# A change to a kernel

A Trainium2 kernel in raw Bass. Each change is traced through the code before it is run; then its result is given, and at the end why.

## The inputs

From the reference program:

~~~python
D_MODEL = 2048
BATCH = 1
SEQ = 256
DEPTH = 1
CHUNK = 64
D_HGRN = D_MODEL // 2
HGRN_HEAD_DIM = 128
HGRN_HEADS = D_HGRN // HGRN_HEAD_DIM
D_POOL = D_MODEL - D_HGRN
POOL_WINDOWS = (2, 4, 8, 16)
N_POOL_GROUPS = len(POOL_WINDOWS)
POOL_GROUP_DIM = D_POOL // N_POOL_GROUPS
D_IN = 4 * D_HGRN + D_POOL
D_FF = 5632
RMS_EPS = 1e-6
kernel_name = "hymba_style_hgrn2_pool_macaron_block"
_drawn_inputs = setup_inputs
def setup_inputs(seed: int = 0) -> dict:
    key = jax.random.key(seed)
    ks = jax.random.split(key, 20)
    n = jax.random.normal
    def gain(k, d):
        return 1.0 + 0.02 * n(k, (DEPTH, d), jnp.float32)
    return {
        "x": n(ks[0], (BATCH, SEQ, D_MODEL), jnp.float32),
        "ffn1_pre_g": gain(ks[1], D_MODEL),
        "ffn1_w_gate": n(ks[2], (DEPTH, D_MODEL, D_FF), jnp.float32) * D_MODEL ** -0.5,
        "ffn1_w_up": n(ks[3], (DEPTH, D_MODEL, D_FF), jnp.float32) * D_MODEL ** -0.5,
        "ffn1_w_down": n(ks[4], (DEPTH, D_FF, D_MODEL), jnp.float32) * D_FF ** -0.5,
        "ffn1_post_g": gain(ks[5], D_MODEL),
        "mix_pre_g": gain(ks[6], D_MODEL),
        "w_in": n(ks[7], (DEPTH, D_MODEL, D_IN), jnp.float32) * D_MODEL ** -0.5,
        "hgrn_lb_logits": n(ks[8], (DEPTH + 1, D_HGRN), jnp.float32),
        "hgrn_g_norm": gain(ks[9], HGRN_HEAD_DIM),
        "w_pool": n(ks[10], (DEPTH, N_POOL_GROUPS, POOL_GROUP_DIM, POOL_GROUP_DIM), jnp.float32) * POOL_GROUP_DIM ** -0.5,
        "pool_scale": gain(ks[11], D_POOL),
        "w_out": n(ks[12], (DEPTH, D_MODEL, D_MODEL), jnp.float32) * D_MODEL ** -0.5,
        "mix_post_g": gain(ks[13], D_MODEL),
        "ffn2_pre_g": gain(ks[14], D_MODEL),
        "ffn2_w_gate": n(ks[15], (DEPTH, D_MODEL, D_FF), jnp.float32) * D_MODEL ** -0.5,
        "ffn2_w_up": n(ks[16], (DEPTH, D_MODEL, D_FF), jnp.float32) * D_MODEL ** -0.5,
        "ffn2_w_down": n(ks[17], (DEPTH, D_FF, D_MODEL), jnp.float32) * D_FF ** -0.5,
        "ffn2_post_g": gain(ks[18], D_MODEL),
    }
def setup_inputs(seed=0):
    import zlib
    import numpy as np
    out = dict(_drawn_inputs(seed))
    spreads = {}
    factors = {'ffn1_pre_g': 3.28,
     'ffn1_post_g': 4.731,
     'hgrn_g_norm': 24.148,
     'pool_scale': 18.369,
     'mix_post_g': 10.977,
     'ffn2_pre_g': 18.521,
     'ffn2_post_g': 35.168}
    for name, (base, spread) in spreads.items():
        noise = np.random.default_rng([zlib.crc32(name.encode()), seed]).standard_normal(out[name].shape)
        drawn = base * np.exp(spread * noise) if base else spread * noise
        out[name] = __import__('jax').numpy.asarray(drawn.astype(out[name].dtype))
    for name, factor in factors.items():
        out[name] = (out[name] * factor).astype(out[name].dtype)
    return out
~~~

## The kernel

This version passes the check below.

~~~python
import concourse.bass as bass
from concourse import mybir
from concourse.alu_op_type import AluOpType as ALU
from contextlib import ExitStack
P = 128
SEQ, D, FF = 256, 2048, 5632
TOK = SEQ // P
KC = D // P
FC = FF // P
NT = 512
FTILES = FF // NT
DN = D // NT
DH = D // 2
HEADS = DH // P
INTILES = 5 * DH // NT
WINDOWS = (2, 4, 8, 16)
WMAX = max(WINDOWS)
EPS = 1e-6
LEVELS = (1, 2, 4, 8, 16, 32, 64)
RAW = 4
RING = 4
AHEAD = RING - 1
U1 = 0
D1 = U1 + 16 * FTILES
IN = D1 + 2 * FC
OUT = IN + 8 * INTILES
U2 = OUT + 2 * KC
D2 = U2 + 16 * FTILES
END = D2 + 2 * FC
G_FFN1, G_MIX, G_FFN2, LB0, LB1, PSC = 0, 16, 32, 48, 56, 64
VROWS = 72
VEARLY = G_MIX
TB = (4, 5, 6)
JUNK = 7
def build(nc, x_d, g1pre_d, w1g_d, w1u_d, w1d_d, g1post_d, mixpre_d, win_d, lb_d, gnorm_d,
          wpool_d, psc_d, wout_d, mixpost_d, g2pre_d, w2g_d, w2u_d, w2d_d, g2post_d, out_d):
    f32 = mybir.dt.float32
    f32r = mybir.dt.float32r
    i32 = mybir.dt.int32
    ACT = mybir.ActivationFunctionType
    AX = mybir.AxisListType
    K = 1024
    base = (nc.sbuf_base + 63) // 64 * 64
    def at(name, kib, shape, dt=f32):
        return nc.alloc_sbuf_tensor_at(name, shape, dt, offset=base + int(kib * K))
    raw = at("raw", 0, [P, RAW, 2048])
    whi = at("whi", 32, [P, RING, 1024], f32r)
    wlo = at("wlo", 48, [P, RING, 1024], f32r)
    hT_hi = at("hT_hi", 64, [P, FC, SEQ], f32r)
    hT_lo = at("hT_lo", 108, [P, FC, SEQ], f32r)
    xT_hi = at("xT_hi", 152, [P, KC, SEQ], f32r)
    xT_lo = at("xT_lo", 168, [P, KC, SEQ], f32r)
    x = at("x", 184, [P, TOK, D])
    nat = at("nat", 200, [P, TOK, NT])
    ident = at("ident", 204, [P, P])
    vrow = at("vrow", 204.5, [P, P])
    vcol = at("vcol", 205, [P, VROWS])
    ss = at("ss", 205.5, [P, 6, TOK, DN])
    ms = at("ms", 205.75, [P, 6, TOK])
    rr = at("rr", 205.875, [P, 6, TOK])
    mhalf = at("mhalf", 206, [P, TOK * HEADS])
    lbt = at("lbt", 206.125, [P, 6, HEADS])
    hss = at("hss", 206.375, [P, TOK, HEADS])
    hms = at("hms", 206.5, [P, TOK, HEADS])
    hrr = at("hrr", 206.625, [P, TOK, HEADS])
    yg = at("yg", 152, [P, DN, TOK, NT])
    gpost = at("gpost", 168, [P, D])
    yT_hi = hT_hi
    yT_lo = hT_lo
    vrest = at("vrest", 64, [P, P])
    T = at("T", 64, [P, HEADS, SEQ])
    pooledT = at("pooledT", 64, [P, HEADS, SEQ])
    u_sb = at("u_sb", 72, [P, TOK, DH])
    qP = at("qP", 80, [P, HEADS, SEQ])
    osq = at("osq", 80, [P, TOK, DH])
    kR = at("kR", 88, [P, HEADS, SEQ])
    orn = at("orn", 88, [P, TOK, DH])
    v_sb = at("v_sb", 96, [P, TOK, DH])
    mask = at("mask", 104, [P, len(LEVELS), P])
    wp_sb = at("wp_sb", 108, [P, 8, 256])
    S = at("S", 124, [P, HEADS, 3 * P])
    sg = at("sg", 136, [P, TOK, DH])
    band = at("band", 144, [P, len(WINDOWS), SEQ + P])
    gn_sb = at("gn_sb", 150.5, [P, P])
    with ExitStack() as ctx:
        ps = [ctx.enter_context(nc.psum_tensor(f"ps{i}", [P, NT], f32)) for i in range(8)]
        def sem(name):
            return ctx.enter_context(nc.semaphore(name))
        raw_in = [sem(f"raw_in{i}") for i in range(RAW)]
        hi_ready, lo_ready = sem("hi_ready"), sem("lo_ready")
        w_used = sem("w_used")
        x_in = [sem(f"x_in{i}") for i in range(DN)]
        vec_in, vrest_in, gain_in, mixw_in = sem("vec_in"), sem("vrest_in"), sem("gain_in"), sem("mixw_in")
        ident_ok, consts_ok = sem("ident_ok"), sem("consts_ok")
        vcol_tr, vcol_ok = sem("vcol_tr"), sem("vcol_ok")
        silu_ok, h_ok = sem("silu_ok"), sem("h_ok")
        h_tr, h_hi, h_lo = sem("h_tr"), sem("h_hi"), sem("h_lo")
        y_done, y_free, y_sq = sem("y_done"), sem("y_free"), sem("y_sq")
        ms_ok, r_ok = sem("ms_ok"), sem("r_ok")
        xn_ok, x_sq = sem("xn_ok"), sem("x_sq")
        x_tr, x_hi, x_lo = sem("x_tr"), sem("x_hi"), sem("x_lo")
        dv, gp = sem("dv"), sem("gp")
        nat_ok, in_tr, in_ev, fk_ok = sem("nat_ok"), sem("in_tr"), sem("in_ev"), sem("fk_ok")
        lb_in, lb_exp = sem("lb_in"), sem("lb_exp")
        lev_ready, lev_done, s_last = sem("lev_ready"), sem("lev_done"), sem("s_last")
        o_done, o_sq, hms_ok, hr_ok, orn_ok = (sem(n) for n in ("o_done", "o_sq", "hms_ok", "hr_ok", "orn_ok"))
        pool_mm, pool_ev, wp_mm, yp_hi, yp_lo = (sem(n) for n in ("pool_mm", "pool_ev", "wp_mm", "yp_hi", "yp_lo"))
        yrec_ok, yr_tr, yr_hi, yr_lo = (sem(n) for n in ("yrec_ok", "yr_tr", "yr_hi", "yr_lo"))
        out_ok = sem("out_ok")
        block = ctx.enter_context(nc.Block())
        in_cols = [DH + NT * t for t in range(2)] + [NT * t for t in range(2)] + \
                  [2 * DH + NT * t for t in range(2)] + [4 * DH + NT * t for t in range(2)] + \
                  [3 * DH + NT * t for t in range(2)]
        out_kc = list(range(KC // 2, KC)) + list(range(KC // 2))
        def flat(ap):
            return ap.rearrange("p a b -> p (a b)")
        @block.sync
        def _(sp):
            def load(first_half, src, chunks, j=0):
                n = first_half // 2
                if not (isinstance(j, int) and first_half + 16 * j < 2 * RAW):
                    sp.wait_ge(lo_ready, j * 16 + (first_half - 2 * RAW + 2))
                dst = raw[:, n % RAW, :].rearrange("p (c f) -> p c f", c=chunks)
                sp.dma_start(dst, src).then_inc(raw_in[n % RAW], 16)
            def up_tile(b, j, wg, wu):
                for m, w in enumerate((wg, wu)):
                    rows = w[0].rearrange("(c p) f -> p c f", p=P)
                    for q in range(4):
                        if b == U1 and isinstance(j, int) and m == 0 and q:
                            load_x(q)
                        load(b + 8 * m + 2 * q, rows[:, 4 * q:4 * q + 4, bass.ds(j * NT, NT)], 4, j)
            def up(b, wg, wu):
                up_tile(b, 0, wg, wu)
                with sp.Fori(1, FTILES) as j:
                    up_tile(b, j, wg, wu)
            def down(b, w, order):
                rows = w[0].rearrange("(c p) n -> p c n", p=P)
                for i in range(2):
                    for n in range(0, len(order), 2):
                        load(b + len(order) * i + n, rows[:, order[n]:order[n] + 2, 1024 * i:1024 * (i + 1)], 2)
            xv = x_d[0].rearrange("(t p) d -> p t d", p=P)
            def load_x(n):
                cols = slice(n * NT, (n + 1) * NT)
                sp.dma_start(x[:, :, cols], xv[:, :, cols]).then_inc(x_in[n], 16)
            sp.dma_start(vrow[0:VEARLY, :], g1pre_d.rearrange("a (c p) -> (a c) p", p=P)).then_inc(vec_in, 16)
            load_x(0)
            up_tile(U1, 0, w1g_d, w1u_d)
            with sp.Fori(1, FTILES) as j:
                up_tile(U1, j, w1g_d, w1u_d)
            down(D1, w1d_d, list(range(FC)))
            rows = win_d[0].rearrange("(c p) f -> p c f", p=P)
            for t in range(INTILES):
                for q in range(4):
                    load(IN + 8 * t + 2 * q, rows[:, 4 * q:4 * q + 4, in_cols[t]:in_cols[t] + NT], 4)
            down(OUT, wout_d, out_kc)
            up(U2, w2g_d, w2u_d)
            down(D2, w2d_d, list(range(FC)))
            ov = out_d[0].rearrange("(t p) d -> p t d", p=P)
            for n in range(DN):
                sp.wait_ge(xn_ok, TOK * DN * 2 + TOK * (n + 1))
                sp.dma_start(ov[:, :, n * NT:(n + 1) * NT], x[:, :, n * NT:(n + 1) * NT]).then_inc(out_ok, 16)
            sp.wait_ge(out_ok, 16 * DN)
        @block.gpsimd
        def _(pool):
            count = [0]
            def link(ins):
                count[0] += 1
                ins.then_inc(gp, 1)
                pool.wait_ge(gp, count[0])
            link(nc.gpsimd.memset(ident[:], 0.0))
            nc.gpsimd.affine_select(out=ident[:], in_=ident[:], compare_op=ALU.not_equal, fill=1.0, base=0,
                                    pattern=[[-1, P]], channel_multiplier=1).then_inc(ident_ok, 1)
            link(nc.gpsimd.memset(mhalf[:], -0.5))
            def inv_root(k, half):
                pool.wait_ge(ms_ok, k + 1)
                ins = nc.gpsimd.tensor_tensor(rr[:, k, :], ms[:, k, :], mhalf[:, 0:TOK], ALU.pow)
                if half:
                    link(ins)
                    ins = nc.gpsimd.tensor_scalar(rr[:, k, :], rr[:, k, :], 0.5, None, ALU.mult)
                ins.then_inc(r_ok, 1)
            def load_gain(b, gain):
                pool.wait_ge(w_used, b)
                pool.dma_start(gpost[:], gain[0:1, :].broadcast_to([P, D])).then_inc(gain_in, 16)
            inv_root(0, False)
            load_gain(D1, g1post_d)
            inv_root(1, True)
            pool.wait_ge(w_used, IN)
            pool.dma_start(gn_sb[:], gnorm_d[0:1, :].broadcast_to([P, P])).then_inc(mixw_in, 16)
            pool.dma_start(wp_sb[:], wpool_d[0].rearrange("g (c p) d -> p (g c) d", p=P)).then_inc(mixw_in, 16)
            inv_root(2, False)
            for wi, w in enumerate(WINDOWS):
                link(nc.gpsimd.memset(band[:, wi, :], 1.0 / w))
                for t in range(w - 1):
                    link(nc.gpsimd.memset(band[:, wi, t:t + 1], 1.0 / (t + 1)))
                for c0, n in ((0, SEQ), (SEQ, P)):
                    b = band[:, wi, c0:c0 + n]
                    link(nc.gpsimd.affine_select(out=b, in_=b, compare_op=ALU.is_ge, fill=0.0, base=0,
                                                 pattern=[[1, n]], channel_multiplier=-1))
                    link(nc.gpsimd.affine_select(out=b, in_=b, compare_op=ALU.is_ge, fill=0.0, base=w - 1,
                                                 pattern=[[-1, n]], channel_multiplier=1))
                    link(nc.gpsimd.tensor_tensor(b[:, 0:P], b[:, 0:P], ident[:], ALU.subtract))
            for li, m in enumerate(LEVELS):
                link(nc.gpsimd.memset(mask[:, li, :], 1.0))
                n = P // (2 * m)
                for blk in range(2):
                    v = mask[:, li, 64 * blk:64 * blk + 64].rearrange("p (j m) -> p j m", m=m)
                    link(nc.gpsimd.affine_select(out=v, in_=v, compare_op=ALU.is_ge, fill=0.0, base=0,
                                                 pattern=[[-2 * m, n], [0, m]], channel_multiplier=1))
                    ins = nc.gpsimd.affine_select(out=v, in_=v, compare_op=ALU.is_ge, fill=0.0, base=m - 1,
                                                  pattern=[[2 * m, n], [0, m]], channel_multiplier=-1)
                    if li < len(LEVELS) - 1 or blk == 0:
                        link(ins)
            ins.then_inc(consts_ok, 1)
            pool.wait_ge(hms_ok, 1)
            nc.gpsimd.tensor_tensor(flat(hrr[:]), flat(hms[:]), mhalf[:], ALU.pow).then_inc(hr_ok, 1)
            load_gain(OUT, mixpost_d)
            inv_root(3, False)
            inv_root(4, False)
            load_gain(D2, g2post_d)
            inv_root(5, True)
        @block.scalar
        def _(act):
            def hi(g, j=0):
                if isinstance(j, int) and g + 16 * j >= END:
                    return
                act.wait_ge(raw_in[g // 2 % RAW], j * 32 + 16 * (g // 2 // RAW + 1))
                if not (isinstance(j, int) and g + 16 * j < RING):
                    act.wait_ge(w_used, j * 16 + (g - RING + 1))
                nc.scalar.activation(whi[:, g % RING, :], raw[:, g // 2 % RAW, 1024 * (g % 2):1024 * (g % 2 + 1)],
                                     ACT.Copy).then_inc(hi_ready, 1)
            squares = {x_sq: 0, y_sq: 0}
            before = []
            def square(dst, src, signal):
                if before:
                    act.wait_ge(*before[-1])
                squares[signal] += 1
                before.append((signal, squares[signal]))
                nc.scalar.activation(ps[JUNK][:], src, ACT.Square, accum_out=dst).then_inc(signal, 1)
            def x_hi_part(step, g0, s):
                act.wait_ge(x_tr, 8 * step + s + 1)
                for c in range(2):
                    k = 2 * s + c
                    ins = nc.scalar.activation(xT_hi[:, k, :], ps[TB[s % 3]][:, c * SEQ:(c + 1) * SEQ],
                                               ACT.Copy, scale=vcol[:, g0 + k:g0 + k + 1])
                ins.then_inc(x_hi, 1)
            def x_square(k, step, n):
                for t in range(TOK):
                    if step:
                        act.wait_ge(xn_ok, TOK * DN * (step - 1) + TOK * n + t + 1)
                    square(ss[:, k, t, n:n + 1], x[:, t, n * NT:(n + 1) * NT], x_sq)
            def hidden_hi(f, j):
                for c in range(2):
                    act.wait_ge(h_tr, j * 2 + (2 * FTILES * f + 1 + c))
                    nc.scalar.activation(flat(hT_hi[:, bass.ds(j * 4 + 2 * c, 2), :]), ps[4 + c][:],
                                         ACT.Copy).then_inc(h_hi, 1)
            def up_tile(b, j):
                f, k, step = (0, 0, 0) if b == U1 else (1, 4, 2)
                first = isinstance(j, int)
                for h in range(16):
                    if first and 6 <= h < 6 + DN:
                        x_square(k, step, h - 6)
                    if not first and h == 4:
                        hidden_hi(f, j - 1)
                    if h == (13 if first else 8):
                        act.wait_ge(w_used, j * 16 + (b + 8))
                        if first:
                            act.wait_ge(r_ok, k + 1)
                        for t in range(TOK):
                            nc.scalar.activation(nat[:, t, :], ps[t][:], ACT.Silu,
                                                 scale=rr[:, k, t:t + 1]).then_inc(silu_ok, 1)
                    hi(b + h + AHEAD, j)
                    if first and h < KC // 2 - 2:
                        x_hi_part(step, G_FFN2 if f else G_FFN1, h + 2)
            def up(b):
                up_tile(b, 0)
                with act.Fori(1, FTILES) as j:
                    up_tile(b, j)
                hidden_hi(0 if b == U1 else 1, FTILES - 1)
            def y_squares(k, d, b, i, n):
                if n:
                    act.wait_ge(w_used, b)
                else:
                    act.wait_ge(y_done, 2 * d + i + 1)
                for t in range(TOK):
                    square(ss[:, k, t, 2 * i + n:2 * i + n + 1], ps[2 * n + t][:], y_sq)
            def pair_end(k, d, b, i):
                y_squares(k, d, b, i, 0)
                y_squares(k, d, b, i, 1)
                hi(b + AHEAD - 1)
            def down(b, d, k):
                for i in range(2):
                    for h in range(FC - 1):
                        hi(b + FC * i + h + AHEAD)
                    pair_end(k, d, b + FC * (i + 1), i)
            for row, vec in ((G_MIX, mixpre_d), (G_FFN2, g2pre_d), (LB0, lb_d), (PSC, psc_d)):
                rows = vec.rearrange("a (c p) -> (a c) p", p=P)
                act.dma_start(vrest[row - VEARLY:row - VEARLY + rows.shape[0], :], rows).then_inc(vrest_in, 16)
            act.wait_ge(vcol_ok, 1)
            x_hi_part(0, G_FFN1, 0)
            x_hi_part(0, G_FFN1, 1)
            for g in range(AHEAD):
                hi(g)
            up(U1)
            down(D1, 0, 1)
            x_hi_part(1, G_MIX, 0)
            x_hi_part(1, G_MIX, 1)
            for p in range(8 * INTILES):
                t, h = p // 8, p % 8
                if 4 <= p < 4 + DN:
                    x_square(2, 1, p - 4)
                if p == 10:
                    act.wait_ge(lb_in, 1)
                    nc.scalar.activation(lbt[:, 0:2, :], lbt[:, 0:2, :], ACT.Exp).then_inc(lb_exp, 1)
                if 1 <= t <= 4 and h == 4:
                    act.wait_ge(in_tr, t)
                    dst, fn = (T, ACT.Sigmoid) if t <= 2 else (qP, ACT.Copy)
                    h0 = 4 * ((t - 1) % 2)
                    for c in range(2):
                        nc.scalar.activation(flat(dst[:, h0 + 2 * c:h0 + 2 * c + 2, :]), ps[4 + c][:],
                                             fn).then_inc(in_ev, 1)
                if p == 65:
                    act.wait_ge(lev_done, len(LEVELS) + 2)
                    for c in range(2):
                        nc.scalar.activation(S[:, 4 * c:4 * c + 4, 2 * P:3 * P],
                                             ps[6 + c][:].rearrange("p (h t) -> p h t", h=4),
                                             ACT.Copy).then_inc(s_last, 1)
                if p == 68:
                    act.wait_ge(o_done, 1)
                    for c in range(4):
                        nc.scalar.activation(osq[:, c // 2, NT * (c % 2):NT * (c % 2 + 1)], ps[4 + c][:],
                                             ACT.Square).then_inc(o_sq, 1)
                if p == 73:
                    act.wait_ge(pool_mm, 1)
                    for c in range(2):
                        nc.scalar.activation(flat(pooledT[:, 2 * c:2 * c + 2, :]), ps[4 + c][:],
                                             ACT.Copy).then_inc(pool_ev, 1)
                if p == 76:
                    act.wait_ge(wp_mm, 1)
                    for c in range(8):
                        ins = nc.scalar.activation(yT_hi[:, 8 + c, :], ps[4 + c // 2][:, SEQ * (c % 2):SEQ * (c % 2 + 1)],
                                                   ACT.Copy, scale=vcol[:, PSC + c:PSC + c + 1])
                        if c % 2:
                            ins.then_inc(yp_hi, 1)
                hi(IN + p + AHEAD)
                if p < KC // 2 - 2:
                    x_hi_part(1, G_MIX, p + 2)
                if h == 7:
                    act.wait_ge(w_used, IN + 8 * t + 8)
                    if t == 0:
                        act.wait_ge(r_ok, 3)
                    if 1 <= t <= 3:
                        act.wait_ge(in_tr, t)
                    dst = nat if t < 4 else (v_sb, u_sb, sg)[(t - 4) // 2]
                    c0 = 0 if t < 4 else NT * (t % 2)
                    for b in range(TOK):
                        nc.scalar.activation(dst[:, b, c0:c0 + NT], ps[2 * (t % 2) + b][:],
                                             ACT.Silu if t >= 8 else ACT.Copy,
                                             scale=rr[:, 2, b:b + 1]).then_inc(nat_ok, 1)
            for i in range(2):
                for h in range(KC):
                    if i == 0 and h in (0, 4):
                        act.wait_ge(yr_tr, h // 4 + 1)
                        for c in range(2):
                            nc.scalar.activation(flat(yT_hi[:, h + 2 * c:h + 2 * c + 2, :]), ps[4 + h // 2 + c][:],
                                                 ACT.Copy).then_inc(yr_hi, 1)
                    if h < KC - 1:
                        hi(OUT + KC * i + h + AHEAD)
                pair_end(3, 1, OUT + KC * (i + 1), i)
            x_hi_part(2, G_FFN2, 0)
            x_hi_part(2, G_FFN2, 1)
            up(U2)
            down(D2, 2, 5)
        @block.vector
        def _(dve):
            count = [0]
            V = nc.vector
            def link(ins):
                count[0] += 1
                ins.then_inc(dv, 1)
                dve.wait_ge(dv, count[0])
            def lo(g, j=0):
                if isinstance(j, int) and g + 16 * j >= END:
                    return
                dve.wait_ge(hi_ready, j * 16 + (g + 1))
                V.tensor_tensor(wlo[:, g % RING, :], raw[:, g // 2 % RAW, 1024 * (g % 2):1024 * (g % 2 + 1)],
                                whi[:, g % RING, :].bitcast(f32), ALU.subtract).then_inc(lo_ready, 1)
            def x_lo_part(step, g0, s):
                dve.wait_ge(x_hi, 8 * step + s + 1)
                for c in range(2):
                    k = 2 * s + c
                    ins = V.scalar_tensor_tensor(out=xT_lo[:, k, :], in0=ps[TB[s % 3]][:, c * SEQ:(c + 1) * SEQ],
                                                 scalar=vcol[:, g0 + k:g0 + k + 1], in1=xT_hi[:, k, :].bitcast(f32),
                                                 op0=ALU.mult, op1=ALU.subtract)
                ins.then_inc(x_lo, 1)
            def mean_square(k, signal, n):
                dve.wait_ge(signal, n)
                link(V.tensor_reduce(out=ms[:, k, :], in_=ss[:, k, :, :], op=ALU.add, axis=AX.X))
                V.tensor_scalar(ms[:, k, :], ms[:, k, :], 1.0 / D, EPS, ALU.mult, ALU.add).then_inc(ms_ok, 1)
            def hidden_lo(f, j):
                for c in range(2):
                    dve.wait_ge(h_hi, j * 2 + (2 * FTILES * f + 1 + c))
                    V.tensor_tensor(flat(hT_lo[:, bass.ds(j * 4 + 2 * c, 2), :]), ps[4 + c][:],
                                    flat(hT_hi[:, bass.ds(j * 4 + 2 * c, 2), :]).bitcast(f32),
                                    ALU.subtract).then_inc(h_lo, 1)
            def up_tile(b, j):
                f, k, step = (0, 0, 0) if b == U1 else (1, 4, 2)
                first = isinstance(j, int)
                for h in range(16):
                    if first and h == 11:
                        mean_square(k, x_sq, TOK * DN * (step + 1))
                    if not first and h == 4:
                        hidden_lo(f, j - 1)
                    lo(b + h + AHEAD, j)
                    if first:
                        x_after_half(step, 3, G_FFN2 if f else G_FFN1, h)
                dve.wait_ge(w_used, j * 16 + (b + 16))
                for t in range(TOK):
                    dve.wait_ge(silu_ok, j * 2 + (2 * FTILES * f + t + 1))
                    V.scalar_tensor_tensor(out=nat[:, t, :], in0=ps[2 + t][:], scalar=rr[:, k, t:t + 1],
                                           in1=nat[:, t, :], op0=ALU.mult, op1=ALU.mult).then_inc(h_ok, 1)
            def up(b):
                up_tile(b, 0)
                with dve.Fori(1, FTILES) as j:
                    up_tile(b, j)
                hidden_lo(0 if b == U1 else 1, FTILES - 1)
            def y_gain(d, i, tiles):
                for n, t in tiles:
                    dve.wait_ge(y_sq, 8 * d + 4 * i + 2 * n + t + 1)
                    c = 2 * i + n
                    V.tensor_tensor(yg[:, c, t, :], ps[2 * n + t][:], gpost[:, c * NT:(c + 1) * NT],
                                    ALU.mult).then_inc(y_free, 1)
            def pair_end(d, k, b, i, g0):
                y_gain(d, i, ((0, 0), (0, 1), (1, 0)))
                if i:
                    mean_square(k, y_sq, 8 * (d + 1))
                y_gain(d, i, ((1, 1),))
                if i:
                    residual(d, k, g0)
                lo(b + AHEAD - 1)
            def residual(d, k, g0):
                dve.wait_ge(r_ok, k + 1)
                dve.wait_ge(y_free, 12 * (d + 1))
                for n in range(2 if g0 is not None else DN):
                    residual_tile(k, n)
                if g0 is not None:
                    x_lo_part(d + 1, g0, 0)
                    x_lo_part(d + 1, g0, 1)
            def residual_tile(k, n):
                for t in range(TOK):
                    xt = x[:, t, n * NT:(n + 1) * NT]
                    V.scalar_tensor_tensor(out=xt, in0=yg[:, n, t, :], scalar=rr[:, k, t:t + 1], in1=xt,
                                           op0=ALU.mult, op1=ALU.add).then_inc(xn_ok, 1)
            def x_after_half(step, k, g0, h):
                if h < KC // 2 - 2:
                    x_lo_part(step, g0, h + 2)
                if step and h in (0, 2):
                    residual_tile(k, 2 + h // 2)
            def down(b, d, k, g0):
                dve.wait_ge(gain_in, 16 * (d + 1))
                for i in range(2):
                    for h in range(FC - 1):
                        lo(b + FC * i + h + AHEAD)
                    pair_end(d, k, b + FC * (i + 1), i, g0)
            dve.wait_ge(vcol_tr, 1)
            V.tensor_copy(vcol[:, 0:VEARLY], ps[0][:, 0:VEARLY]).then_inc(vcol_ok, 1)
            dve.wait_ge(vcol_ok, 1)
            x_lo_part(0, G_FFN1, 0)
            x_lo_part(0, G_FFN1, 1)
            for g in range(AHEAD):
                lo(g)
            dve.wait_ge(vcol_tr, 2)
            V.tensor_copy(vcol[:, VEARLY:VROWS], ps[3][:, 0:VROWS - VEARLY]).then_inc(vcol_ok, 1)
            up(U1)
            down(D1, 0, 1, G_MIX)
            def level_pairs(tensor, m):
                return flat(tensor[:]).rearrange("p (g two m) -> p g two m", two=2, m=m)
            def take_level(li):
                m = LEVELS[li]
                dve.wait_ge(lev_done, li + 2)
                for c in range(2):
                    for q in range(4):
                        h = 4 * c + q
                        dst = S[:, h, 0:SEQ].rearrange("p (g two m) -> p g two m", two=2, m=m)[:, :, 1, :]
                        msk = mask[:, li, :].rearrange("p (g m) -> p g m", m=m).bitcast(i32)
                        V.copy_predicated(dst, msk, ps[6 + c][:, P * q:P * (q + 1)].rearrange("p (g m) -> p g m", m=m))
            def next_level(li):
                m = LEVELS[li]
                q, k, f = level_pairs(qP, m), level_pairs(kR, m), level_pairs(T, m)
                n = 1024 // m
                whole = [f[:, :, side, m - 1:m].broadcast_to([P, n, m]) for side in range(2)]
                V.tensor_tensor(q[:, :, 1, :], q[:, :, 1, :], whole[0], ALU.mult)
                ins = V.tensor_tensor(k[:, :, 0, :], k[:, :, 0, :], whole[1], ALU.mult)
                if li < len(LEVELS) - 1:
                    link(ins)
                    ins = V.tensor_tensor(f[:, :, 1, m - 1:m], f[:, :, 1, m - 1:m], f[:, :, 0, m - 1:m], ALU.mult)
                link(ins)
            for p in range(8 * INTILES):
                t, h = p // 8, p % 8
                if p == 7:
                    l0, l1, tmp, lb, omlb, rec = (lbt[:, n, :] for n in range(6))
                    link(V.tensor_tensor(tmp, vcol[:, LB0:LB0 + 8], vcol[:, LB1:LB1 + 8], ALU.max))
                    V.tensor_tensor(l0, vcol[:, LB0:LB0 + 8], tmp, ALU.subtract)
                    V.tensor_tensor(l1, vcol[:, LB1:LB1 + 8], tmp, ALU.subtract).then_inc(lb_in, 1)
                if p == 8:
                    mean_square(2, x_sq, TOK * DN * 2)
                if p == 11:
                    dve.wait_ge(lb_exp, 1)
                    link(V.tensor_tensor(tmp, l0, l1, ALU.add))
                    link(V.reciprocal(rec, tmp))
                    link(V.tensor_tensor(lb, l0, rec, ALU.mult))
                    link(V.tensor_scalar(omlb, lb, -1.0, 1.0, ALU.mult, ALU.add))
                if t in (1, 2) and h == 5:
                    dve.wait_ge(in_ev, 2 * t)
                    h0 = 4 * (t - 1)
                    for hh in range(h0, h0 + 4):
                        ins = V.tensor_scalar(T[:, hh, :], T[:, hh, :], omlb[:, hh:hh + 1], lb[:, hh:hh + 1],
                                              ALU.mult, ALU.add)
                    link(ins)
                    V.tensor_scalar(flat(kR[:, h0:h0 + 4, :]), flat(T[:, h0:h0 + 4, :]), -1.0, 1.0,
                                    ALU.mult, ALU.add).then_inc(fk_ok, 1)
                if p == 40:
                    dve.wait_ge(lev_done, 1)
                    for c in range(4):
                        for q in range(2):
                            V.tensor_tensor(S[:, 2 * c + q, 0:SEQ].rearrange("p (b t) -> p b t", b=2),
                                            ps[4 + c][:, SEQ * q:SEQ * (q + 1)].rearrange("p (b t) -> p b t", b=2),
                                            ident[:].unsqueeze(1).broadcast_to([P, 2, P]), ALU.mult)
                    link(V.tensor_tensor(flat(qP[:]), flat(qP[:]), flat(T[:]), ALU.mult))
                    V.sem_inc(lev_ready, 1)
                    dve.wait_ge(consts_ok, 1)
                if p > 40 and (p - 40) % 3 == 0 and (p - 40) // 3 <= len(LEVELS):
                    li = (p - 40) // 3 - 1
                    take_level(li)
                    next_level(li)
                    V.sem_inc(lev_ready, 1)
                if p == 69:
                    dve.wait_ge(o_sq, 4)
                    link(V.tensor_reduce(out=hss[:], in_=osq[:].rearrange("p t (h v) -> p t h v", v=P),
                                         op=ALU.add, axis=AX.X))
                    V.tensor_scalar(hms[:], hss[:], 1.0 / P, EPS, ALU.mult, ALU.add).then_inc(hms_ok, 1)
                if p == 70:
                    dve.wait_ge(hr_ok, 1)
                    for c in range(4):
                        b, h0 = c // 2, 4 * (c % 2)
                        V.tensor_tensor(orn[:, b, P * h0:P * (h0 + 4)].rearrange("p (h v) -> p h v", v=P),
                                        ps[4 + c][:].rearrange("p (h v) -> p h v", v=P),
                                        hrr[:, b, h0:h0 + 4].unsqueeze(2).broadcast_to([P, 4, P]),
                                        ALU.mult).then_inc(orn_ok, 1)
                if p == 71:
                    dve.wait_ge(mixw_in, 32)
                    dve.wait_ge(orn_ok, 4)
                    o3 = orn[:].rearrange("p t (h v) -> p (t h) v", v=P)
                    link(V.tensor_tensor(o3, o3, gn_sb[:].unsqueeze(1).broadcast_to([P, 2 * HEADS, P]), ALU.mult))
                if p == 73:
                    dve.wait_ge(pool_mm, 1)
                    for c in range(2, 4):
                        V.tensor_copy(flat(pooledT[:, 2 * c:2 * c + 2, :]), ps[4 + c][:]).then_inc(pool_ev, 1)
                if p == 75:
                    dve.wait_ge(nat_ok, 18)
                    for b in range(TOK):
                        V.tensor_tensor(orn[:, b, 0:NT], orn[:, b, 0:NT], sg[:, b, 0:NT], ALU.mult).then_inc(yrec_ok, 1)
                if p == 77:
                    for c in range(4):
                        dve.wait_ge(yp_hi, c + 1)
                        for q in range(2):
                            n = 2 * c + q
                            ins = V.scalar_tensor_tensor(out=yT_lo[:, 8 + n, :], in0=ps[4 + c][:, SEQ * q:SEQ * (q + 1)],
                                                         scalar=vcol[:, PSC + n:PSC + n + 1],
                                                         in1=yT_hi[:, 8 + n, :].bitcast(f32),
                                                         op0=ALU.mult, op1=ALU.subtract)
                        ins.then_inc(yp_lo, 1)
                lo(IN + p + AHEAD)
                x_after_half(1, 1, G_MIX, p)
            dve.wait_ge(nat_ok, 20)
            for b in range(TOK):
                V.tensor_tensor(orn[:, b, NT:DH], orn[:, b, NT:DH], sg[:, b, NT:DH], ALU.mult).then_inc(yrec_ok, 1)
            for i in range(2):
                for h in range(KC):
                    if i == 0 and h in (0, 4):
                        for c in range(2):
                            dve.wait_ge(yr_hi, h // 2 + c + 1)
                            V.tensor_tensor(flat(yT_lo[:, h + 2 * c:h + 2 * c + 2, :]), ps[4 + h // 2 + c][:],
                                            flat(yT_hi[:, h + 2 * c:h + 2 * c + 2, :]).bitcast(f32),
                                            ALU.subtract).then_inc(yr_lo, 1)
                    if h < KC - 1:
                        lo(OUT + KC * i + h + AHEAD)
                if i == 0:
                    dve.wait_ge(gain_in, 32)
                pair_end(1, 3, OUT + KC * (i + 1), i, G_FFN2)
            up(U2)
            down(D2, 2, 5, None)
        @block.tensor
        def _(pe):
            mm = nc.tensor.matmul
            def three(bank, a_hi, a_lo, s, c0, start, stop):
                mm(bank, a_hi, whi[:, s, c0:c0 + NT], start=start, stop=False)
                mm(bank, a_hi, wlo[:, s, c0:c0 + NT], start=False, stop=False)
                return mm(bank, a_lo, whi[:, s, c0:c0 + NT], start=False, stop=stop)
            def narrow_half(g, j, n, banks, wait=None):
                pe.wait_ge(lo_ready, j * 16 + (g + 1))
                for c in range(2):
                    k = 2 * n + c
                    for t in range(TOK):
                        ins = three(banks[t][:], xT_hi[:, k, t * P:(t + 1) * P], xT_lo[:, k, t * P:(t + 1) * P],
                                    g % RING, c * NT, k == 0, k == KC - 1)
                ins.then_inc(w_used, 1)
            def wide_tile(g, n, first, last, k, a_hi, a_lo, i=0, free=None):
                for t in range(TOK):
                    if free is not None:
                        pe.wait_ge(y_free, i * 4 + (free + 2 * n + t + 1))
                    ins = three(ps[2 * n + t][:], a_hi[:, k, t * P:(t + 1) * P], a_lo[:, k, t * P:(t + 1) * P],
                                g % RING, n * NT, first, last)
                return ins
            def wide_pair(b, order, a_hi, a_lo, free, before, i=0, per=0):
                last = len(order) - 1
                for h, k in enumerate(order[:-2]):
                    before(h)
                    pe.wait_ge(lo_ready, i * per + (b + h + 1))
                    for n in range(2):
                        ins = wide_tile(b + h, n, h == 0, False, k, a_hi, a_lo, i, free if h == 0 else None)
                    ins.then_inc(w_used, 1)
                pe.wait_ge(lo_ready, i * per + (b + last + 1))
                for n in range(2):
                    for h in (last - 1, last):
                        ins = wide_tile(b + h, n, False, h == last, order[h], a_hi, a_lo)
                        if n and h < last:
                            ins.then_inc(w_used, 1)
                    if n == 0:
                        ins.then_inc(y_done, 1)
                ins.then_inc(w_used, 1)
            def transpose_x(step, s):
                if step:
                    pe.wait_ge(xn_ok, 8 * (step - 1) + 2 * (s // 2) + 2)
                elif s % 2 == 0:
                    pe.wait_ge(x_in[s // 2], 16)
                if 8 * step + s >= 3:
                    pe.wait_ge(x_lo, 8 * step + s - 2)
                for c in range(2):
                    k = 2 * s + c
                    for t in range(TOK):
                        ins = nc.tensor.transpose(ps[TB[s % 3]][:, c * SEQ + t * P:c * SEQ + (t + 1) * P],
                                                  x[:, t, k * P:(k + 1) * P], ident[:])
                ins.then_inc(x_tr, 1)
            def x_before_half(step, h):
                if h == 0:
                    transpose_x(step, 0)
                if h + 1 < KC // 2:
                    transpose_x(step, h + 1)
                pe.wait_ge(x_lo, 8 * step + h + 1)
            def transpose_tile(src, c0, banks, signal, each):
                for c in range(2):
                    for q in range(2):
                        for t in range(TOK):
                            n = c0 + P * (2 * c + q)
                            ins = nc.tensor.transpose(ps[banks[c]][:, q * SEQ + t * P:q * SEQ + (t + 1) * P],
                                                      src[:, t, n:n + P], ident[:])
                    if each or c:
                        ins.then_inc(signal, 1)
            def hidden(f, j):
                pe.wait_ge(h_ok, j * 2 + (2 * FTILES * f + 2))
                if not isinstance(j, int) or j:
                    pe.wait_ge(h_lo, j * 2 + 2 * FTILES * f)
                transpose_tile(nat, 0, (4, 5), h_tr, True)
            def up_tile(b, j):
                f, step = (0, 0) if b == U1 else (1, 2)
                first = isinstance(j, int)
                for h in range(16):
                    if not first and h == 3:
                        hidden(f, j - 1)
                    if first and h < 8:
                        x_before_half(step, h)
                    if first and not f and h == 1:
                        n = VROWS - VEARLY
                        pe.wait_ge(vrest_in, 64)
                        nc.tensor.transpose(ps[3][:, 0:n], vrest[0:n, :], ident[0:n, 0:n]).then_inc(vcol_tr, 1)
                    if first and not f and h == 8:
                        pe.wait_ge(vcol_ok, 2)
                    if h == 0 and (f or not first):
                        pe.wait_ge(silu_ok, j * 2 + 2 * FTILES * f)
                    if h == 8 and (f or not first):
                        pe.wait_ge(h_ok, j * 2 + 2 * FTILES * f)
                    narrow_half(b + h, j, h % 8, ps[0:2] if h < 8 else ps[2:4])
            def up(b):
                up_tile(b, 0)
                with pe.Fori(1, FTILES) as j:
                    up_tile(b, j)
                hidden(0 if b == U1 else 1, FTILES - 1)
            def down(b, d):
                pe.sem_inc(y_free, 4)
                f = 0 if b == D1 else 1
                pe.wait_ge(h_lo, 2 * FTILES * (f + 1) - 2)
                def before(h):
                    if h == FC - 4:
                        pe.wait_ge(h_lo, 2 * FTILES * (f + 1))
                with pe.Fori(0, 2) as i:
                    wide_pair(b, list(range(FC)), hT_hi, hT_lo, 12 * d, before, i, FC)
            pe.wait_ge(ident_ok, 1)
            pe.wait_ge(vec_in, 16)
            nc.tensor.transpose(ps[0][:, 0:VEARLY], vrow[0:VEARLY, :], ident[0:VEARLY, 0:VEARLY]).then_inc(vcol_tr, 1)
            up(U1)
            down(D1, 0)
            for p in range(8 * INTILES):
                t, h = p // 8, p % 8
                if t == 0:
                    x_before_half(1, h)
                if h == 0 and t >= 2:
                    pe.wait_ge(nat_ok, 2 * (t - 1))
                narrow_half(IN + p, 0, h, ps[2 * (t % 2):2 * (t % 2) + 2])
                if 1 <= t <= 4 and h == 2:
                    pe.wait_ge(nat_ok, 2 * t)
                    if t > 1:
                        pe.wait_ge(in_ev, 2 * (t - 1))
                    transpose_tile(nat, 0, (4, 5), in_tr, False)
                if p == 37:
                    pe.wait_ge(in_ev, 8)
                    pe.wait_ge(fk_ok, 2)
                    for hh in range(HEADS):
                        for b in range(TOK):
                            n = 2 * hh + b
                            ins = mm(ps[4 + n // 4][:, P * (n % 4):P * (n % 4 + 1)], kR[:, hh, P * b:P * (b + 1)],
                                     qP[:, hh, P * b:P * (b + 1)], start=True, stop=True)
                    ins.then_inc(lev_done, 1)
                if p >= 41 and (p - 41) % 3 == 0 and (p - 41) // 3 < len(LEVELS):
                    li = (p - 41) // 3
                    m = LEVELS[li]
                    pe.wait_ge(lev_ready, li + 1)
                    for hh in range(HEADS):
                        for b in range(TOK):
                            n = 2 * hh + b
                            right = qP[:, hh, P * b:P * (b + 1)].rearrange("p (g two m) -> p g two m", two=2, m=m)
                            ins = mm(ps[6 + n // 8][:, 64 * (n % 8):64 * (n % 8 + 1)].rearrange("p (g m) -> p g m", m=m),
                                     kR[:, hh, P * b:P * (b + 1)], right[:, :, 1, :], start=True, stop=True)
                    ins.then_inc(lev_done, 1)
                if p == 62:
                    pe.wait_ge(lev_ready, len(LEVELS) + 1)
                    for hh in range(HEADS):
                        ins = mm(ps[6 + hh // 4][:, P * (hh % 4):P * (hh % 4 + 1)], kR[:, hh, 0:P],
                                 qP[:, hh, P:2 * P], start=True, stop=True)
                    ins.then_inc(lev_done, 1)
                if p == 66:
                    pe.wait_ge(s_last, 2)
                    pe.wait_ge(nat_ok, 12)
                    for hh in range(HEADS):
                        cols = slice(P * (hh % 4), P * (hh % 4 + 1))
                        vc = slice(P * hh, P * (hh + 1))
                        mm(ps[4 + hh // 4][:, cols], S[:, hh, 0:P], v_sb[:, 0, vc], start=True, stop=True)
                        mm(ps[6 + hh // 4][:, cols], S[:, hh, 2 * P:3 * P], v_sb[:, 0, vc], start=True, stop=False)
                        ins = mm(ps[6 + hh // 4][:, cols], S[:, hh, P:2 * P], v_sb[:, 1, vc], start=False, stop=True)
                    ins.then_inc(o_done, 1)
                if p == 71:
                    pe.wait_ge(orn_ok, 4)
                    pe.wait_ge(nat_ok, 16)
                    pe.wait_ge(consts_ok, 1)
                    for n in range(8):
                        dst = ps[4 + n // 2][:, SEQ * (n % 2):SEQ * (n % 2 + 1)]
                        mm(dst, u_sb[:, 0, P * n:P * (n + 1)], band[:, n // 2, 0:SEQ], start=True, stop=False)
                        ins = mm(dst[:, P:SEQ], u_sb[:, 1, P * n:P * (n + 1)], band[:, n // 2, SEQ:SEQ + P],
                                 start=False, stop=True)
                    ins.then_inc(pool_mm, 1)
                if p == 74:
                    pe.wait_ge(pool_ev, 4)
                    pe.wait_ge(mixw_in, 32)
                    for g in range(4):
                        for db in range(2):
                            for cb in range(2):
                                ins = mm(ps[4 + g][:, SEQ * db:SEQ * (db + 1)], wp_sb[:, 2 * g + cb, P * db:P * (db + 1)],
                                         pooledT[:, 2 * g + cb, :], start=cb == 0, stop=cb == 1)
                    ins.then_inc(wp_mm, 1)
                if p == 78:
                    pe.wait_ge(yrec_ok, 2)
                    pe.wait_ge(yp_lo, 4)
                    transpose_tile(orn, 0, (4, 5), yr_tr, False)
            pe.wait_ge(nat_ok, 20)
            pe.sem_inc(y_free, 4)
            def before_first(h):
                if h == 3:
                    pe.wait_ge(yrec_ok, 4)
                    transpose_tile(orn, NT, (6, 7), yr_tr, False)
                if h in (8, 12):
                    pe.wait_ge(yr_lo, 2 * (h // 4 - 1))
            wide_pair(OUT, out_kc, yT_hi, yT_lo, 12, before_first)
            wide_pair(OUT + KC, out_kc, yT_hi, yT_lo, 16, lambda h: None)
            up(U2)
            down(D2, 2)
_INS = ["x", "ffn1_pre_g", "ffn1_w_gate", "ffn1_w_up", "ffn1_w_down", "ffn1_post_g", "mix_pre_g", "w_in",
        "hgrn_lb_logits", "hgrn_g_norm", "w_pool", "pool_scale", "w_out", "mix_post_g", "ffn2_pre_g",
        "ffn2_w_gate", "ffn2_w_up", "ffn2_w_down", "ffn2_post_g"]
_OUTS = [((1, SEQ, D), "float32")]
def kernel(**inputs):
    import numpy as _np
    import concourse.bacc as _bacc
    from concourse import mybir as _mybir
    from concourse.bass_utils import run_bass_kernel_spmd as _run
    nc = _bacc.Bacc("TRN2", target_bir_lowering=False, num_devices=1)
    arrays, args = {}, []
    for name in _INS:
        a = _np.ascontiguousarray(inputs[name])
        arrays[f"in_{name}_dram"] = a
        args.append(nc.dram_tensor(f"in_{name}_dram", a.shape, _mybir.dt.from_np(a.dtype), kind="ExternalInput").ap())
    for i, (shape, dtype) in enumerate(_OUTS):
        dt = _mybir.dt.from_np(_np.dtype(dtype))
        args.append(nc.dram_tensor(f"out_{i}_dram", shape, dt, kind="ExternalOutput").ap())
    build(nc, *args)
    r = _run(nc, [arrays], core_ids=[0])
    return r.results[0]["out_0_dram"]
~~~

## The check

Each version is built for the chip and then run in the instruction-level simulator with its race detector on. The run must end, and the outputs must be finite and agree with the reference within bounds. A version can fail by a data race, a semaphore race, a deadlock, NaN or inf, wrong values, a read of memory that it has not written, or a refusal by the build. The simulator fills memory that was never written with NaN and refuses most reads of bytes that still belong to an earlier tile. The race detector takes semaphore waits and drains, with what follows from them, as order. Queue order serves between TensorE's matmuls and transposes, except in the row-tile case below; on another engine it does not order a compute instruction's write after an earlier compute instruction's read, whatever the distance. It also counts as data races, when nothing orders them, two engines on one PSUM bank and 32-partition quadrant, reads included; two matmuls from different row tiles of one tiling mode into one bank and quadrant; and two Pool instructions in which different Q7 cores both read or both write the same 16 partitions, the cores being counted from each operand's start partition. A wait on an engine's compute instruction covers its earlier compute instructions. Most reads of SBUF or PSUM bytes last written under another tensor's name are refused, padding included.

## Change 1, to the kernel above

~~~diff
--- before.py
+++ after.py
@@ -30,6 +30,7 @@
 G_FFN1, G_MIX, G_FFN2, LB0, LB1, PSC = 0, 16, 32, 48, 56, 64
 VROWS = 72
 VEARLY = G_MIX
+BY_DMA = (5, 13)
 TB = (4, 5, 6)
 JUNK = 7
 def build(nc, x_d, g1pre_d, w1g_d, w1u_d, w1d_d, g1post_d, mixpre_d, win_d, lb_d, gnorm_d,
@@ -46,6 +47,7 @@
     raw = at("raw", 0, [P, RAW, 2048])
     whi = at("whi", 32, [P, RING, 1024], f32r)
     wlo = at("wlo", 48, [P, RING, 1024], f32r)
+    wacc = at("wacc", 48, [P, RING, 1024])
     hT_hi = at("hT_hi", 64, [P, FC, SEQ], f32r)
     hT_lo = at("hT_lo", 108, [P, FC, SEQ], f32r)
     xT_hi = at("xT_hi", 152, [P, KC, SEQ], f32r)
@@ -89,6 +91,7 @@
         raw_in = [sem(f"raw_in{i}") for i in range(RAW)]
         hi_ready, lo_ready = sem("hi_ready"), sem("lo_ready")
         w_used = sem("w_used")
+        neg_ok, acc_in = sem("neg_ok"), sem("acc_in")
         x_in = [sem(f"x_in{i}") for i in range(DN)]
         vec_in, vrest_in, gain_in, mixw_in = sem("vec_in"), sem("vrest_in"), sem("gain_in"), sem("mixw_in")
         ident_ok, consts_ok = sem("ident_ok"), sem("consts_ok")
@@ -181,7 +184,18 @@
             def load_gain(b, gain):
                 pool.wait_ge(w_used, b)
                 pool.dma_start(gpost[:], gain[0:1, :].broadcast_to([P, D])).then_inc(gain_in, 16)
+            def residual_halves(b, wg, wu):
+                f = 0 if b == U1 else 1
+                for j in range(1, FTILES):
+                    for m, (h, w) in enumerate(zip(BY_DMA, (wg, wu))):
+                        c = 2 * (h % 8)
+                        rows = w[0].rearrange("(c p) f -> p c f", p=P)
+                        dst = wacc[:, (b + h) % RING, :].rearrange("p (c f) -> p c f", c=2)
+                        pool.wait_ge(neg_ok, j * 2 + (2 * (FTILES - 1) * f + m - 1))
+                        pool.dma_start(dst, rows[:, c:c + 2, bass.ds(j * NT, NT)],
+                                       accum_op=ALU.add).then_inc(acc_in, 16)
             inv_root(0, False)
+            residual_halves(U1, w1g_d, w1u_d)
             load_gain(D1, g1post_d)
             inv_root(1, True)
             pool.wait_ge(w_used, IN)
@@ -216,6 +230,7 @@
             load_gain(OUT, mixpost_d)
             inv_root(3, False)
             inv_root(4, False)
+            residual_halves(U2, w2g_d, w2u_d)
             load_gain(D2, g2post_d)
             inv_root(5, True)
         @block.scalar
@@ -228,6 +243,10 @@
                     act.wait_ge(w_used, j * 16 + (g - RING + 1))
                 nc.scalar.activation(whi[:, g % RING, :], raw[:, g // 2 % RAW, 1024 * (g % 2):1024 * (g % 2 + 1)],
                                      ACT.Copy).then_inc(hi_ready, 1)
+            def hi_and_minus(g, j):
+                hi(g, j)
+                nc.scalar.activation(wlo[:, g % RING, :], raw[:, g // 2 % RAW, 1024 * (g % 2):1024 * (g % 2 + 1)],
+                                     ACT.Copy, scale=-1.0).then_inc(neg_ok, 1)
             squares = {x_sq: 0, y_sq: 0}
             before = []
             def square(dst, src, signal):
@@ -268,7 +287,10 @@
                         for t in range(TOK):
                             nc.scalar.activation(nat[:, t, :], ps[t][:], ACT.Silu,
                                                  scale=rr[:, k, t:t + 1]).then_inc(silu_ok, 1)
-                    hi(b + h + AHEAD, j)
+                    if not first and h + AHEAD in BY_DMA:
+                        hi_and_minus(b + h + AHEAD, j)
+                    else:
+                        hi(b + h + AHEAD, j)
                     if first and h < KC // 2 - 2:
                         x_hi_part(step, G_FFN2 if f else G_FFN1, h + 2)
             def up(b):
@@ -410,7 +432,13 @@
                         mean_square(k, x_sq, TOK * DN * (step + 1))
                     if not first and h == 4:
                         hidden_lo(f, j - 1)
-                    lo(b + h + AHEAD, j)
+                    if not first and h + AHEAD in BY_DMA:
+                        m = BY_DMA.index(h + AHEAD)
+                        dve.wait_ge(neg_ok, j * 2 + (2 * (FTILES - 1) * f + m - 1))
+                        dve.wait_ge(lo_ready, j * 16 + (b + h + AHEAD))
+                        dve.sem_inc(lo_ready, 1)
+                    else:
+                        lo(b + h + AHEAD, j)
                     if first:
                         x_after_half(step, 3, G_FFN2 if f else G_FFN1, h)
                 dve.wait_ge(w_used, j * 16 + (b + 16))
@@ -679,6 +707,8 @@
                         pe.wait_ge(silu_ok, j * 2 + 2 * FTILES * f)
                     if h == 8 and (f or not first):
                         pe.wait_ge(h_ok, j * 2 + 2 * FTILES * f)
+                    if not first and h in BY_DMA:
+                        pe.wait_ge(acc_in, j * 32 + (32 * (FTILES - 1) * f + 16 * BY_DMA.index(h) - 16))
                     narrow_half(b + h, j, h % 8, ps[0:2] if h < 8 else ps[2:4])
             def up(b):
                 up_tile(b, 0)
~~~

### Trace

1. The diff, hunk by hunk.
- `BY_DMA = (5, 13)`: two half indices inside a 16-half up tile.
- `wacc = at("wacc", 48, [P, RING, 1024])`: a new f32 name on the bytes of `wlo` (f32r, KiB 48 to 64). No new space.
- New semaphores `neg_ok` and `acc_in`.
- Pool `residual_halves`: for j = 1..10, two accumulating DMAs from `wg`, `wu` into `wacc[:, (b + h) % RING, :]`, waiting on `neg_ok`, incrementing `acc_in` by 16. Called after `inv_root(0, False)` and after `inv_root(4, False)`.
- ScalarE `hi_and_minus`: `hi`, then a Copy of `raw` with `scale=-1.0` into `wlo[:, g % RING, :]`, incrementing `neg_ok`.
- ScalarE `up_tile`: uses it when `h + AHEAD` is 5 or 13 (h = 2, 10) and `not first`.
- VectorE `up_tile`: for those halves `lo` becomes two waits and `dve.sem_inc(lo_ready, 1)`.
- TensorE `up_tile`: a wait on `acc_in` before halves 5 and 13 when `not first`.

2. Indices. U1 = 0, FTILES = 11, D1 = 176, IN = 264, OUT = 344, U2 = 376. For U1 the slots are 5 % 4 = 1 and 13 % 4 = 1; for U2, 381 % 4 = 1 and 389 % 4 = 1. The term 16j does not move the slot. `c = 2 * (5 % 8) = 10`, and 13 % 8 = 5 gives 10 too. In the sync code, load q = 2 holds chunks 8..11, and its odd half (5 for gate, 13 for up) holds chunks 10 and 11 at columns j·512. The DMA source `rows[:, 10:12, ds(j * NT, NT)]` is the same data, shape [128, 2, 512] on both sides. Indices agree.

3. Legality. The Trainium skill, DMA: Bandwidth & Descriptors, gives accumulation during DMA to the GpSimd queue only; `pool.dma_start` is that queue. Source and `wacc` are both f32, so no cast joins the accumulate. The page warns that an accumulate must not overlap another access to its bytes, which steps 4 to 6 test. The Copy has SBUF input, an immediate scale and an f32r SBUF output. The diff prints nothing illegal.

4. `neg_ok` counts. ScalarE alone increments it, twice per j, in order. The wait is 2j + 20f + m − 1. For f = 0: j = 1 gives 1, 2; j = 5 gives 9, 10; j = 10 gives 19, 20. For f = 1: j = 1 gives 21, 22; j = 10 gives 39, 40. These equal the running count, so each DMA follows its own negated copy.

5. `acc_in` counts. The wait is 32j + 320f + 16m − 16: 16, 32 at j = 1; 304, 320 at j = 10; 336 at f = 1, j = 1; 640 at the end. Can two DMAs be in flight on this one semaphore? The DMA for half 13 needs `neg_ok` 2. That copy follows `hi(13, j)`, which holds `act.wait_ge(w_used, j * 16 + (g - RING + 1))`, 26 at j = 1. TensorE reaches 26 only after half 5, which waited for `acc_in` 16. The next DMA (j = 2, half 5) needs `w_used` ≥ 34, past half 13 of j = 1. One DMA at a time, so each count has one meaning.

6. Overwrite of slot 1. The negated copy for g = 5, j = 1 (global half 21) overwrites `wlo[:, 1, :]`, last read by TensorE for half 17. `hi` waits `w_used` ≥ 18 on the same ScalarE queue just before it, which covers half 17. The next writer, `lo` for half 25, waits `hi_ready` ≥ 26, and that `hi` waited `w_used` ≥ 22, after TensorE's use of half 21 and so after the DMA. `hi` and the copy both only read `raw` and write different tensors. Ordered.

7. `lo_ready`. Can the sequencer increment overtake the previous `lo`? `dve.wait_ge(lo_ready, j * 16 + (b + h + AHEAD))` is 21 at j = 1, h = 2: halves 0..20 have completed. The increment makes 22, the value `narrow_half` needs. The removed wait was `hi_ready`; the `neg_ok` wait is on a later ScalarE instruction and covers `hi`. The sync reload of the `raw` slot waits on `lo_ready`, which now follows both ScalarE reads through `neg_ok`. The count stays one per half.

8. Deadlock? Pool enters `residual_halves(U1, ...)` after `r_ok` 1, which only the first tile needs. `load_gain(D1, ...)` waits `w_used` ≥ 176, later than all 20 DMAs. For U2, `inv_root(4, False)` precedes the loop and `load_gain(D2, ...)` follows it. TensorE's half 21 needs `neg_ok` 1, which needs `w_used` 18 and the `raw` load of that half. No cycle.

9. The new name: who writes these bytes as `wacc` before they are read as `wacc`? The DMA has `accum_op=ALU.add`, and the same DMA page states that an accumulate reads its destination and writes it later. The first one, j = 1, m = 0, reads `wacc[:, 1, :]`, bytes 53,248 to 57,343 past `base` in each partition. Their last writer is `nc.scalar.activation(wlo[:, g % RING, :], ..., scale=-1.0)`, under the name `wlo`; before that `lo` wrote them, also as `wlo`. No line writes `wacc` except this DMA. The check refuses most reads of bytes last written under another tensor's name, and this read is one.

10. The second crossing. If the destination read of the DMA went unexamined, the bytes might then count as last written as `wacc`; nothing printed settles that. After `acc_in` ≥ 16, `three` issues `mm(bank, a_hi, wlo[:, s, c0:c0 + NT], ...)` with s = 1, a read as `wlo` of bytes that the DMA wrote through `wacc`.

11. Values. `lo` gave `raw − whi`. The new path stores −`raw` through an f32r output, then adds the f32 weight. If the f32r write rounds both signs alike, the sum is `raw − whi` again; if it does not round, both paths give 0. The Trainium skill does not say how that write rounds. The DMA result reaches TensorE without passing an f32r write, a small difference in a low term. Step 9 comes before any output exists.

12. Weighing. Indices, counts and ordering close in steps 2 to 8, so no race or hang is expected. The name mismatch of step 9 occurs on every schedule, at the first accumulating DMA in tile j = 1 of U1. A build refusal over f32 data feeding an f32r operand would come earlier but no printed line shows such a check. The forecast is a refused read of bytes that belong to another tensor's name.

Verdict before the run: it reads memory that it has not written, or goes out of bounds (chance of passing: 7 in 100).

### Result

The version read memory that it had not written, or went out of bounds.

~~~text
RuntimeError: Attempt to read data for sbuf tensor wacc_52 (id: 9) accessed memory that's potentially conflicting with
  - wlo_51 (line 46, 
~~~

## Trying a fix

Step 9 of the trace found this fault. The message's `wacc_52` is its `wacc`, read by the accumulating DMA; the conflicting `wlo_51`, from line 46, holds the negated copy. The message is cut after line 46. A simple repair keeps the copy, the DMA and the matmul on one tensor. A `wlo` view as f32 also closes step 10.

~~~diff
--- before.py
+++ after.py
@@ -48,5 +48,4 @@
     whi = at("whi", 32, [P, RING, 1024], f32r)
     wlo = at("wlo", 48, [P, RING, 1024], f32r)
-    wacc = at("wacc", 48, [P, RING, 1024])
     hT_hi = at("hT_hi", 64, [P, FC, SEQ], f32r)
     hT_lo = at("hT_lo", 108, [P, FC, SEQ], f32r)
@@ -191,5 +190,5 @@
                         c = 2 * (h % 8)
                         rows = w[0].rearrange("(c p) f -> p c f", p=P)
-                        dst = wacc[:, (b + h) % RING, :].rearrange("p (c f) -> p c f", c=2)
+                        dst = wlo[:, (b + h) % RING, :].rearrange("p (c f) -> p c f", c=2).bitcast(f32)
                         pool.wait_ge(neg_ok, j * 2 + (2 * (FTILES - 1) * f + m - 1))
                         pool.dma_start(dst, rows[:, c:c + 2, bass.ds(j * NT, NT)],
~~~

The copy, the accumulating DMA and the matmul now all name `wlo`, so neither crossing remains. The bitcast keeps both DMA sides f32, and no count, wait, address or space total moves. The new risk is that the build now sees an f32 write into a tensor that feeds f32r matmuls and refuses it; the separate name may have hidden that. The waits of steps 4 to 8 hold on recount, so a pass is somewhat more likely than not. Chance of passing: 60 in 100.

The patched version was refused by the build.

~~~text
DOES NOT COMPILE: [INTERNAL_ERROR] [NCC_INLA001] Unhandled exception with message: === BIR verification failed ===
Reason: Instruction output is consumed by FP32r matmult I-3608 but is not rounded to FP32r
Instruction: I-543
Opcode: DMACopy
Instruction Source: (DMACopy: I-543)Source Kernel "kernel:"File "kernel.py",line 194
Output index: 0
Argument AP:
Access Pattern: [[4096,128],[512,2],[1,512]]
Offset: 1024
Memory Location: {wlo_51}@SB<0,65664>(128x16384)#Internal DebugInfo: <wlo_51||[128, 4, 1024]>
~~~

### A second try, on top of the first

The run shows the first try's patch fell short: no name conflict is reported, and the build stops first. It refuses DMACopy I-543, line 194, because its output reaches FP32r matmult I-3608 unrounded. Offset 1024 is slot 1 of `wlo`, and [512,2],[1,512] is the two-chunk `dst`. The negated Copy writes f32r, but `.bitcast(f32)` makes the accumulating DMA, the last writer before `three` reads `wlo`, an f32 one. Step 11 noted the missing f32r write without drawing a refusal from it. A repair must round the sum as `lo` did. Dropping the bitcast makes the destination f32r; by the Trainium skill, DMA: Bandwidth & Descriptors, that is a cast, which the GpSimd queue offers. Both halves share this line. A separate rounding pass would put engine work back.

~~~diff
--- before.py
+++ after.py
@@ -190,5 +190,5 @@
                         c = 2 * (h % 8)
                         rows = w[0].rearrange("(c p) f -> p c f", p=P)
-                        dst = wlo[:, (b + h) % RING, :].rearrange("p (c f) -> p c f", c=2).bitcast(f32)
+                        dst = wlo[:, (b + h) % RING, :].rearrange("p (c f) -> p c f", c=2)
                         pool.wait_ge(neg_ok, j * 2 + (2 * (FTILES - 1) * f + m - 1))
                         pool.dma_start(dst, rows[:, c:c + 2, bass.ds(j * NT, NT)],
~~~

Every writer of `wlo` now writes f32r, so the build has a rounded producer for the matmul, and one tensor name remains. Slots, counts and waits are unchanged. The risk is the combination: the DMA now both casts and accumulates, features printed as available on the GpSimd queue but not shown joined. The build or the simulator may refuse the pair. If it is taken, the sum stays `raw` minus its rounded value, and the ordering already recounted should hold. Chance of passing: 63 in 100.

The patched version passed the check.

The pass confirms that the build and the simulator accept one f32r tensor for the negated copy, the accumulating DMA and the matmul, with values within bounds; the patched version was not run on a chip. It cures both refusals, adds no wait and keeps the DMA path for both halves in both FFNs. The f32r destination was tested only together with the shared name. The code shows no other place to mend.

## Why change 1 failed

Two rules decide the case. The check refuses most reads of SBUF or PSUM bytes last written under another tensor's name, and an accumulating DMA reads its destination. The build refuses an FP32r matmult whose operand's own tensor is written by a DMA such as this one that does not round to FP32r; its own message states this. The change met the first refusal through one line, the f32 `wacc` on the bytes of `wlo`. That line also left the DMA's output unrounded, but the build passed that version and refused only once the DMA wrote `wlo` itself through an f32 view.

Before the change `lo` was the one writer of those bytes. It wrote them as `wlo`, through an f32r output, so `three` read them under the same name and rounded.

On the name only the checker objects: `pool.wait_ge(neg_ok, ...)` orders the DMA after the write, so a chip would read the intended bytes. No version was run on a chip.

The trace in hindsight. Step 9 holds. Step 10's matmul read was not reached, and the patched version lacks the crossing, having no `wacc`. Step 12 raised a build refusal over f32 data for an f32r operand and set it aside, as no printed line showed such a check. The failing version did pass the build, but the first try met that refusal. Step 11 saw that the DMA result skips an f32r write and called it a small difference in a low term; to the build it was a refusal. The patched version keeps the waits of steps 4 to 8, which supports those counts in the simulator. Values with an f32 destination were never run.

To carry over. When a change adds a second name on bytes that already have one, find the reads under each name and the name of the last write before each; the destination of an accumulating DMA counts as a read. When the names are merged, check also that a DMA such as this one that writes an f32r matmul operand has an f32r output.
